# A change to a kernel

A Trainium2 kernel in Tile. Each change is traced through the code before it is run; then its result is given, and at the end why.

## The reference

~~~python
import jax, jax.numpy as jnp
from jax import lax
import numpy as np
D_MODEL = 1024
BATCH = 1
SEQ = 512
DEPTH = 2
N_A_LAYERS = DEPTH // 2
N_B_LAYERS = DEPTH - N_A_LAYERS
HG_EXPAND = 128
HG_HEADS = D_MODEL // HG_EXPAND
HG_DV = D_MODEL // HG_HEADS
HG_CHUNK = 32
ATT_HEAD_DIM = 64
ATT_Q_HEADS = D_MODEL // ATT_HEAD_DIM
ATT_KV_HEADS = 2
ATT_GROUP = ATT_Q_HEADS // ATT_KV_HEADS
WINDOW = 128
D_FF = 2816
CONV_WIDTH = 3
EPS = 1e-6
kernel_name = 'yoco_hgrn2_swa_sink_alibi_convffn'
F32 = jnp.float32
def rms_norm(x, g):
    xf = x.astype(F32)
    xf = xf * lax.rsqrt(jnp.mean(xf * xf, axis=-1, keepdims=True) + EPS)
    return (xf * g.astype(F32)).astype(x.dtype)
def alibi_slopes(n_heads):
    return jnp.asarray(2.0 ** (-8.0 * np.arange(1, n_heads + 1) / n_heads), F32)
def hgrn2_chunked(q, k, v, logf):
    b_, s_, h_, dk = q.shape
    dv = v.shape[-1]
    n_chunks = s_ // HG_CHUNK
    def to_chunks(t):
        return t.reshape(b_, n_chunks, HG_CHUNK, h_, t.shape[-1]).transpose(1, 0, 3, 2, 4)
    qc, kc, vc, gc = to_chunks(q), to_chunks(k), to_chunks(v), to_chunks(logf)
    causal = jnp.tril(jnp.ones((HG_CHUNK, HG_CHUNK), bool))[:, :, None]
    def step(state, inp):
        qb, kb, vb, gb = inp
        cum = jnp.cumsum(gb, axis=2)
        o_inter = jnp.einsum('bhtk,bhkv->bhtv', qb * jnp.exp(cum), state)
        rel = cum[:, :, :, None, :] - cum[:, :, None, :, :]
        decay = jnp.exp(jnp.where(causal, rel, -jnp.inf))
        scores = jnp.einsum('bhtk,bhsk,bhtsk->bhts', qb, kb, decay)
        o_intra = jnp.einsum('bhts,bhsv->bhtv', scores, vb)
        last = cum[:, :, -1:, :]
        new_state = (jnp.exp(last[:, :, 0, :])[..., None] * state
                     + jnp.einsum('bhsk,bhsv->bhkv', kb * jnp.exp(last - cum), vb))
        return new_state, o_inter + o_intra
    s0 = jnp.zeros((b_, h_, dk, dv), F32)
    _, o = lax.scan(step, s0, (qc, kc, vc, gc))
    return o.transpose(1, 0, 3, 2, 4).reshape(b_, s_, h_, dv)
def hgrn2_mixer(x, w_in, lower_bound, out_norm, w_out):
    b_, s_, _ = x.shape
    q, f, i, g = jnp.split(x @ w_in, 4, axis=-1)
    q = jax.nn.silu(q.astype(F32)) * HG_EXPAND ** -0.5
    forget = lower_bound + (1.0 - lower_bound) * jax.nn.sigmoid(f.astype(F32))
    logf = jnp.log(forget)
    k = 1.0 - forget
    heads = lambda t: t.reshape(b_, s_, HG_HEADS, -1)
    o = hgrn2_chunked(heads(q), heads(k), heads(i.astype(F32)), heads(logf))
    o = rms_norm(o, out_norm) * jax.nn.silu(heads(g.astype(F32)))
    return o.reshape(b_, s_, D_MODEL).astype(x.dtype) @ w_out
def shared_kv(h, kv_norm, w_kv):
    b_, s_, _ = h.shape
    k, v = jnp.split(rms_norm(h, kv_norm) @ w_kv, 2, axis=-1)
    return (k.reshape(b_, s_, ATT_KV_HEADS, ATT_HEAD_DIM),
            v.reshape(b_, s_, ATT_KV_HEADS, ATT_HEAD_DIM))
def swa_sink_attention(x, k, v, w_q, sinks, w_o):
    b_, s_, _ = x.shape
    nb = s_ // WINDOW
    q = (x @ w_q).reshape(b_, nb, WINDOW, ATT_KV_HEADS, ATT_GROUP, ATT_HEAD_DIM)
    def band(t):
        tb = t.reshape(b_, nb, WINDOW, ATT_KV_HEADS, ATT_HEAD_DIM)
        prev = jnp.pad(tb[:, :-1], ((0, 0), (1, 0), (0, 0), (0, 0), (0, 0)))
        return jnp.concatenate([prev, tb], axis=2)
    kb, vb = band(k), band(v)
    scores = jnp.einsum('bnqkgd,bnskd->bnkgqs', q.astype(F32), kb.astype(F32)) * ATT_HEAD_DIM ** -0.5
    q_idx = jnp.arange(WINDOW)[:, None] + WINDOW
    k_idx = jnp.arange(2 * WINDOW)[None, :]
    dist = q_idx - k_idx
    key_abs = (jnp.arange(nb) * WINDOW)[:, None] + jnp.arange(2 * WINDOW)[None, :] - WINDOW
    valid = ((dist >= 0) & (dist < WINDOW))[None] & (key_abs >= 0)[:, None, :]
    slopes = alibi_slopes(ATT_Q_HEADS).reshape(ATT_KV_HEADS, ATT_GROUP)
    scores = scores - slopes[:, :, None, None] * dist.astype(F32)
    scores = jnp.where(valid[None, :, None, None], scores, -jnp.inf)
    sink = sinks.astype(F32).reshape(ATT_KV_HEADS, ATT_GROUP)[None, None, :, :, None, None]
    m = jnp.maximum(jnp.max(scores, axis=-1, keepdims=True), sink)
    e = jnp.exp(scores - m)
    probs = e / (jnp.sum(e, axis=-1, keepdims=True) + jnp.exp(sink - m))
    out = jnp.einsum('bnkgqs,bnskd->bnqkgd', probs, vb.astype(F32))
    return out.reshape(b_, s_, ATT_Q_HEADS * ATT_HEAD_DIM).astype(x.dtype) @ w_o
def conv_ffn(x, w_up, conv_w, conv_b, w_down):
    s_ = x.shape[1]
    gate, val = jnp.split(x @ w_up, 2, axis=-1)
    gp = jnp.pad(gate, ((0, 0), (CONV_WIDTH - 1, 0), (0, 0)))
    conv = conv_b
    for j in range(CONV_WIDTH):
        conv = conv + conv_w[j] * gp[:, j:j + s_]
    return (jax.nn.silu(conv) * val) @ w_down
def setup_inputs(seed: int = 0) -> dict:
    key = jax.random.key(seed)
    ks = jax.random.split(key, 18)
    D = D_MODEL
    HQD = ATT_Q_HEADS * ATT_HEAD_DIM
    KVD = ATT_KV_HEADS * ATT_HEAD_DIM
    def w(k, shape, fan_in):
        return jax.random.normal(k, shape, F32) * fan_in ** -0.5
    def gain(k, shape):
        return 1.0 + 0.02 * jax.random.normal(k, shape, F32)
    return {
        'x': jax.random.normal(ks[0], (BATCH, SEQ, D), F32),
        'hg_norm': gain(ks[1], (N_A_LAYERS, D)),
        'hg_w_in': w(ks[2], (N_A_LAYERS, D, 4 * D), D),
        'hg_lb_logits': 0.1 * jax.random.normal(ks[3], (N_A_LAYERS + 1, D), F32),
        'hg_out_norm': gain(ks[4], (N_A_LAYERS, HG_DV)),
        'hg_w_out': w(ks[5], (N_A_LAYERS, D, D), D),
        'kv_norm': gain(ks[6], (D,)),
        'w_kv': w(ks[7], (D, 2 * KVD), D),
        'attn_norm': gain(ks[8], (N_B_LAYERS, D)),
        'attn_w_q': w(ks[9], (N_B_LAYERS, D, HQD), D),
        'attn_sinks': 0.5 * jax.random.normal(ks[10], (N_B_LAYERS, ATT_Q_HEADS), F32),
        'attn_w_o': w(ks[11], (N_B_LAYERS, HQD, D), HQD),
        'ffn_norm': gain(ks[12], (DEPTH, D)),
        'ffn_w_up': w(ks[13], (DEPTH, D, 2 * D_FF), D),
        'ffn_conv_w': w(ks[14], (DEPTH, CONV_WIDTH, D_FF), CONV_WIDTH),
        'ffn_conv_b': 0.02 * jax.random.normal(ks[15], (DEPTH, D_FF), F32),
        'ffn_w_down': w(ks[16], (DEPTH, D_FF, D), D_FF),
        'final_norm': gain(ks[17], (D,)),
    }
def reference(x, hg_norm, hg_w_in, hg_lb_logits, hg_out_norm, hg_w_out, kv_norm, w_kv,
              attn_norm, attn_w_q, attn_sinks, attn_w_o, ffn_norm, ffn_w_up, ffn_conv_w,
              ffn_conv_b, ffn_w_down, final_norm):
    lower_bounds = jnp.cumsum(jax.nn.softmax(hg_lb_logits.astype(F32), axis=0), axis=0)
    h = x
    k_sh, v_sh = None, None
    for layer in range(DEPTH):
        if layer < N_A_LAYERS:
            a = layer
            h = h + hgrn2_mixer(rms_norm(h, hg_norm[a]), hg_w_in[a], lower_bounds[a],
                                hg_out_norm[a], hg_w_out[a])
        else:
            bi = layer - N_A_LAYERS
            if bi == 0:
                k_sh, v_sh = shared_kv(h, kv_norm, w_kv)
            h = h + swa_sink_attention(rms_norm(h, attn_norm[bi]), k_sh, v_sh,
                                       attn_w_q[bi], attn_sinks[bi], attn_w_o[bi])
        h = h + conv_ffn(rms_norm(h, ffn_norm[layer]), ffn_w_up[layer], ffn_conv_w[layer],
                         ffn_conv_b[layer], ffn_w_down[layer])
    return rms_norm(h, final_norm)
_drawn_inputs = setup_inputs
def setup_inputs(seed=0):
    import zlib
    import numpy as np
    out = dict(_drawn_inputs(seed))
    spreads = {}
    factors = {'hg_norm': 2.838,
     'hg_lb_logits': 6.956,
     'hg_out_norm': 4.387,
     'kv_norm': 8.0,
     'attn_norm': 8.0,
     'attn_sinks': 89.925,
     'ffn_norm': 3.058,
     'ffn_conv_b': 4.302,
     'final_norm': 23.687}
    for name, (base, spread) in spreads.items():
        noise = np.random.default_rng([zlib.crc32(name.encode()), seed]).standard_normal(out[name].shape)
        drawn = base * np.exp(spread * noise) if base else spread * noise
        out[name] = __import__('jax').numpy.asarray(drawn.astype(out[name].dtype))
    for name, factor in factors.items():
        out[name] = (out[name] * factor).astype(out[name].dtype)
    return out
~~~

## The kernel

This version passes the check below.

~~~python
from contextlib import ExitStack
import numpy as np
import concourse.bass as bass
import concourse.tile as tile
from concourse import mybir
from concourse._compat import with_exitstack
F32 = mybir.dt.float32
F32R = mybir.dt.float32r
U8 = mybir.dt.uint8
AF = mybir.ActivationFunctionType
ALU = mybir.AluOpType
P = 128
D = 1024
S = 512
KT = D // P
NT = S // P
HEADS = 8
FF = 2816
FT = FF // P
EPS = 1e-6
QH = 16
HD = 64
BIG = 3.0e38
SLOPES = [float(np.float32(2.0 ** (-8.0 * (i + 1) / QH))) for i in range(QH)]
MASKS = ((1, 2, 0, 1), (2, 4, 0, 2), (4, 8, 2, 4), (4, 8, 0, 2), (8, 16, 0, 8), (16, 32, 8, 16),
         (16, 32, 0, 8))
V_HG, V_KV, V_AT, V_F0, V_F1, V_FIN, V_LB0, V_LB1 = (8 * i for i in range(8))
V_ON = 64
V_CW = 65
V_CB = V_CW + 2 * 3 * FT
V_SK = V_CB + 2 * FT
NV = V_SK + QH
WARM = 10
C_ID = 0
C_ONE = C_ID + P
C_DIST = C_ONE + P
NCON = C_DIST + 2 * P
@with_exitstack
def trunk(ctx: ExitStack, tc: tile.TileContext, xT, vec, w_qf, w_ig, w_ho, w_kv, w_q, w_o,
          w_up, w_dn, con, msk, out):
    nc = tc.nc
    V, A, G, PE = nc.vector, nc.scalar, nc.gpsimd, nc.tensor
    cpool = ctx.enter_context(tc.tile_pool(name="cpool", bufs=1))
    act = ctx.enter_context(tc.tile_pool(name="act", bufs=40))
    tmp = ctx.enter_context(tc.tile_pool(name="tmp", bufs=2))
    wraw = ctx.enter_context(tc.tile_pool(name="wraw", bufs=4))
    wsp = ctx.enter_context(tc.tile_pool(name="wsp", bufs=3))
    small = ctx.enter_context(tc.tile_pool(name="small", bufs=4))
    psm = ctx.enter_context(tc.tile_pool(name="psm", bufs=2, space=bass.MemoryType.PSUM))
    psa = ctx.enter_context(tc.tile_pool(name="psa", bufs=2, space=bass.MemoryType.PSUM))
    count = [0]
    def nm(s):
        count[0] += 1
        return f"{s}_{count[0]}"
    def slot(dt=F32):
        return act.tile([P, S], dt, tag="a", name=nm("a"))
    def work(tag, shape=(P, S), bufs=2, dt=F32):
        return tmp.tile(list(shape), dt, tag=tag, name=nm(tag), bufs=bufs)
    def mm_bank():
        return psm.tile([P, S], F32, tag="mm", name=nm("mm"))
    def bk_bank():
        return psm.tile([P, S], F32, tag="bk", name=nm("bk"))
    turn = [0]
    def any_bank():
        turn[0] += 1
        return mm_bank() if turn[0] % 2 else bk_bank()
    def aux_pair():
        return psa.tile([P, NT, 256], F32, tag="ax", name=nm("ax"))
    def aux_bank():
        return aux_pair()[:, 0:2].rearrange("p a b -> p (a b)")
    def weights(src, n, parts=1, before=lambda i: None):
        raw = wraw.tile([P, 1024], F32, tag="raw", name=nm("raw"))
        hi = wsp.tile([P, 1024], F32R, tag="whi", name=nm("whi"))
        lo = wsp.tile([P, 1024], F32R, tag="wlo", name=nm("wlo"))
        for i in range(parts):
            c = slice(i * n // parts, (i + 1) * n // parts)
            before(i)
            nc.sync.dma_start(raw[:, c], src[:, c])
            A.copy(hi[:, c], raw[:, c])
            V.tensor_tensor(lo[:, c], raw[:, c], hi[:, c].bitcast(F32), op=ALU.subtract)
        return hi, lo
    def three(ps, ah, al, bh, bl, first, last):
        PE.matmul(ps, ah, bh, start=first, stop=False)
        PE.matmul(ps, ah, bl, start=False, stop=False)
        PE.matmul(ps, al, bh, start=False, stop=last)
    h = cpool.tile([P, KT, S], F32, name="h")
    vecs = cpool.tile([P, NV], F32, name="vecs")
    cons = cpool.tile([P, NCON], F32, name="cons")
    masks = cpool.tile([P, len(MASKS), NT, 64], U8, name="masks")
    nc.sync.dma_start(vecs, vec)
    ident = cons[:, C_ID:C_ID + P]
    ones = cons[:, C_ONE:C_ONE + P]
    distm = cons[:, C_DIST:C_DIST + 2 * P]
    nhalf = cpool.tile([P, 4], F32, name="nhalf")
    G.memset(nhalf, -0.5)
    wz = work("qr", dt=F32R)
    G.memset(wz.bitcast(F32), 0.0)
    wp = mm_bank()
    for i in range(WARM):
        PE.matmul(wp, wz[:, 0:P], wz, start=True, stop=True)
    def col(c):
        return vecs[:, c:c + 1]
    class Norm:
        def __init__(self, gains):
            self.gains = gains
            self.xs = [[] for _ in gains]
            self.acc = None
        def feed(self, k, square=True):
            for i, g in enumerate(self.gains):
                hg = col(g + k)
                xh, xl = slot(F32R), slot(F32R)
                A.activation(xh, h[:, k], AF.Identity, scale=hg)
                V.scalar_tensor_tensor(xl, h[:, k], hg, xh.bitcast(F32), op0=ALU.mult,
                                       op1=ALU.subtract)
                self.xs[i].append((xh, xl))
            if square:
                self.square(k)
        def square(self, k):
            sq = work("acc", bufs=1) if k == 0 else work("kst")
            A.activation(sq, h[:, k], AF.Square)
            if k == 0:
                self.acc = sq
            else:
                G.tensor_tensor(self.acc, self.acc, sq, op=ALU.add)
        def early_square(self, k):
            if k < 4:
                sq = work("acc", bufs=1) if k == 0 else work("kst")
                G.tensor_tensor(sq, h[:, k], h[:, k], op=ALU.mult)
                if k == 0:
                    self.acc = sq
                else:
                    G.tensor_tensor(self.acc, self.acc, sq, op=ALU.add)
                return
            sq = work("state")
            A.activation(sq, h[:, k], AF.Square)
            if k == 4:
                self.late = sq
            else:
                V.tensor_tensor(self.late, self.late, sq, op=ALU.add)
            if k == KT - 1:
                V.tensor_tensor(self.acc, self.acc, self.late, op=ALU.add)
        def stats(self):
            ms = aux_bank()
            for t in range(NT):
                ts = slice(t * P, (t + 1) * P)
                PE.matmul(ms[:, t:t + 1], self.acc[:, ts], ones[:, 0:1], start=True, stop=True)
            var = small.tile([P, NT], F32, tag="var", name=nm("var"))
            V.tensor_scalar(var, ms[:, 0:NT], 1.0 / D, EPS, op0=ALU.mult, op1=ALU.add)
            self.tok = small.tile([P, NT], F32, tag="rtok", name=nm("rtok"), bufs=2)
            G.tensor_tensor(self.tok, var, nhalf, op=ALU.pow)
            dg = work("kst")
            for t in range(NT):
                V.tensor_scalar(dg[:, t * P:(t + 1) * P], ident, self.tok[:, t:t + 1], None,
                                op0=ALU.mult)
            ps = aux_bank()
            PE.matmul(ps, ones, dg, start=True, stop=True)
            self.bc = work("rbc")
            A.copy(self.bc, ps)
    def residual(ps, m, norm):
        V.tensor_tensor(h[:, m], h[:, m], ps, op=ALU.add)
        if norm is not None:
            norm.feed(m)
    def project(ps, src, xs, n=KT, first=True, last=True):
        hi, lo = weights(src, n * P)
        for k in range(n):
            ks = slice(k * P, (k + 1) * P)
            three(ps, hi[:, ks], lo[:, ks], *xs[k], first and k == 0, last and k == n - 1)
    norm = Norm([V_HG])
    lbe = small.tile([P, 2, HEADS], F32, tag="lbe", name="lbe", bufs=1)
    lbm = small.tile([P, HEADS], F32, tag="lbm", name="lbm", bufs=1)
    lb = small.tile([P, HEADS], F32, tag="lb", name="lb", bufs=1)
    omlb = small.tile([P, HEADS], F32, tag="omlb", name="omlb", bufs=1)
    def setup():
        mraw = work("qp", (P, S), 4)[:, 0:len(MASKS) * 64].rearrange("p (l t) -> p l t", t=64)
        nc.sync.dma_start(mraw, msk)
        for c in range(NT):
            V.tensor_copy(masks[:, :, c], mraw)
        l0, l1 = vecs[:, V_LB0:V_LB0 + 8], vecs[:, V_LB1:V_LB1 + 8]
        V.tensor_tensor(lbm, l0, l1, op=ALU.max)
        V.tensor_tensor(lbe[:, 0], l0, lbm, op=ALU.subtract)
        V.tensor_tensor(lbe[:, 1], l1, lbm, op=ALU.subtract)
        A.activation(lbe, lbe, AF.Exp)
        V.tensor_tensor(lbm, lbe[:, 0], lbe[:, 1], op=ALU.add)
        V.reciprocal(lbm, lbm)
        V.tensor_tensor(lb, lbe[:, 0], lbm, op=ALU.mult)
        V.tensor_scalar(omlb, lb, -1.0, 1.0, op0=ALU.mult, op1=ALU.add)
    def token_major(grp, gate, first=False):
        banks = [mm_bank().rearrange("p (t c) -> p t c", t=2) for _ in range(2)]
        for q in range(2):
            def arrive(i):
                if first:
                    k = 4 * q + i
                    nc.sync.dma_start(h[:, k], xT[:, k])
                    norm.feed(k, False)
                    if k < 4:
                        norm.early_square(k)
            hi, lo = weights(w_ig[grp * 2 + q], 1024, 4 if first else 1, arrive)
            if first and q == 1:
                nc.sync.dma_start(cons, con)
                for k in range(4, KT):
                    norm.early_square(k)
            for kk in range(4):
                k = 4 * q + kk
                xh, xl = norm.xs[0][k]
                ws = slice(kk * 256, (kk + 1) * 256)
                for t in range(NT):
                    ts = slice(t * P, (t + 1) * P)
                    ps = banks[t // 2][:, t % 2]
                    for i, (x, w) in enumerate(((xh, hi), (xh, lo), (xl, hi))):
                        PE.matmul(ps, x[:, ts], w[:, ws], start=k == 0 and t % 2 == 0 and i == 0,
                                  stop=k == KT - 1 and t % 2 == 1 and i == 2,
                                  skip_group_check=True)
        res = [slot().rearrange("p (t c) -> p t c", t=2) for _ in range(2)]
        if first:
            return lambda: token_out(res, banks, gate)
        return token_out(res, banks, gate)
    def token_out(res, banks, gate):
        for t in range(NT):
            r, ps = res[t // 2][:, t % 2], banks[t // 2][:, t % 2]
            rt = norm.tok[:, t:t + 1]
            if gate:
                sg = work("sgt", (P, 256))
                A.activation(sg, ps, AF.Sigmoid, scale=rt)
                V.scalar_tensor_tensor(r, ps, rt, sg, op0=ALU.mult, op1=ALU.mult)
            else:
                A.activation(r, ps, AF.Identity, scale=rt)
        return res
    def head_project(hd):
        if hd == 0:
            pair = aux_pair().rearrange("p (i a) b -> p i (a b)", i=2)
            psq, psf = pair[:, 0], pair[:, 1]
        else:
            psq, psf = mm_bank(), mm_bank()
        project(psq, w_qf[2 * hd], norm.xs[0])
        if hd == 0:
            norm.stats()
            vt[0] = vt[0]()
            setup()
        project(psf, w_qf[2 * hd + 1], norm.xs[0])
        qr, fr = work("qr"), work("fr")
        V.tensor_tensor(qr, psq, norm.bc, op=ALU.mult)
        V.tensor_tensor(fr, psf, norm.bc, op=ALU.mult)
        sq = work("sg")
        A.activation(sq, qr, AF.Sigmoid)
        A.activation(fr, fr, AF.Sigmoid)
        mv = work("mva", (P, NT, 192))
        chunks = lambda ap: ap.rearrange("p (c t) -> p c t", c=NT)
        G.tensor_tensor(mv[:, :, 0:P], chunks(qr), chunks(sq), op=ALU.mult)
        V.tensor_scalar(fr, fr, omlb[:, hd:hd + 1], lb[:, hd:hd + 1], op0=ALU.mult, op1=ALU.add)
        return mv, fr
    def front(hd, mv, f):
        ks = work("ks", (P, S), 4)
        qp = work("qp", (P, S), 4)
        st = work("st", (P, NT, P))
        stf = st.rearrange("p c t -> p (c t)")
        V.tensor_scalar(ks, f, -1.0, 1.0, op0=ALU.mult, op1=ALU.add)
        V.tensor_tensor(qp.rearrange("p (c t) -> p c t", c=NT), mv[:, :, 0:P],
                        f.rearrange("p (c t) -> p c t", c=NT), op=ALU.mult)
        def side(ap, b, odd):
            return ap.rearrange("p (n two b) -> p n two b", two=2, b=b)[:, :, odd]
        def packed(ap, i, b):
            return ap[:, :, i * 64:(i + 1) * 64].rearrange("p c (n b) -> p c n b", b=b)
        def chunked(ap):
            return ap.rearrange("p (c n) b -> p c n b", c=NT)
        def scores(width):
            ps = aux_pair()
            for c in range(NT):
                PE.matmul(ps[:, c, 0:width], ks[:, c * P:(c + 1) * P], mv[:, c, 0:width],
                          start=True, stop=True)
            return ps
        def merge(ps, i, b, m):
            V.copy_predicated(chunked(side(stf, b, 1)),
                              masks[:, m].rearrange("p c (n b) -> p c n b", b=b),
                              packed(ps, i, b))
        def total(n, tot, i):
            return tot[:, i::2].unsqueeze(2).broadcast_to([P, n, S // (2 * n)])
        def advance_q(b, tot):
            x = side(qp, b, 1)
            V.tensor_tensor(x, x, total(S // (2 * b), tot, 0), op=ALU.mult)
        def advance_k(b, tot):
            x = side(ks, b, 0)
            V.tensor_tensor(x, x, total(S // (2 * b), tot, 1), op=ALU.mult)
        def double(b, tot):
            n = S // (2 * b)
            nt = (work("tot", (P, 256), 4) if b < 64 else
                  small.tile([P, NT], F32, tag="dec", name=nm("dec")))
            V.tensor_tensor(nt[:, 0:n], tot[:, 0::2], tot[:, 1::2], op=ALU.mult)
            return nt[:, 0:n]
        A.copy(packed(mv[:, :, P:], 0, 1), chunked(side(qp, 1, 1)))
        ps = scores(192)
        advance_q(1, f)
        tot = double(1, f)
        advance_k(1, f)
        V.tensor_tensor(st, ps[:, :, 0:P], ident.unsqueeze(1).broadcast_to([P, NT, P]),
                        op=ALU.mult)
        merge(ps[:, :, P:], 0, 1, 0)
        for m, b in ((1, 2), (4, 8)):
            mv = work("mvb", (P, NT, 192))
            A.copy(packed(mv, 0, b), chunked(side(qp, b, 1)))
            advance_q(b, tot)
            tot2 = double(b, tot)
            A.copy(packed(mv, 1, 2 * b), chunked(side(qp, 2 * b, 1)))
            n4 = S // (4 * b)
            V.tensor_tensor(packed(mv, 2, 2 * b), chunked(side(qp, 2 * b, 1)),
                            chunked(tot[:, 1::4].unsqueeze(2).broadcast_to([P, n4, 2 * b])),
                            op=ALU.mult)
            ps = scores(192)
            advance_q(2 * b, tot2)
            advance_k(b, tot)
            advance_k(2 * b, tot2)
            tot = double(2 * b, tot2)
            merge(ps, 0, b, m)
            merge(ps, 1, 2 * b, m + 1)
            merge(ps, 2, 2 * b, m + 2)
        for b in (32, 64):
            ps = aux_bank()
            for i in range(64 // b):
                r = slice(2 * b * i, 2 * b * i + b)
                for c in range(NT):
                    o = c * P + 2 * b * i
                    PE.matmul(ps[r, c * b:(c + 1) * b], ks[:, o:o + b], qp[:, o + b:o + 2 * b],
                              start=True, stop=True)
                A.copy(st[r, :, 2 * b * i + b:2 * b * (i + 1)],
                       ps[r, 0:NT * b].rearrange("p (c b) -> p c b", c=NT))
            advance_q(b, tot)
            advance_k(b, tot)
            tot = double(b, tot)
        return ks, qp, st, tot
    def back(hd, parts, vt, gs):
        ks, qp, st, tot = parts
        hs = slice((hd % 2) * P, (hd % 2 + 1) * P)
        v = [vt[c // 2][:, c % 2, hs] for c in range(NT)]
        gate = [gs[c // 2][:, c % 2, hs] for c in range(NT)]
        cols = [slice(c * P, (c + 1) * P) for c in range(NT)]
        pt = bk_bank()
        for c in range(NT - 1):
            PE.transpose(pt[:, cols[c]], ks[:, cols[c]], ident)
        kst = work("kst")
        A.copy(kst[:, 0:3 * P], pt[:, 0:3 * P])
        po = bk_bank()
        for c in range(NT):
            PE.matmul(po[:, cols[c]], st[:, c], v[c], start=c == 0, stop=False,
                      skip_group_check=True)
        pk = bk_bank()
        for c in range(NT - 1):
            PE.matmul(pk[:, cols[c]], kst[:, cols[c]], v[c], start=True, stop=True)
        state = work("state")
        V.tensor_copy(state[:, 0:P], pk[:, 0:P])
        for c in range(1, NT - 1):
            V.scalar_tensor_tensor(state[:, cols[c]], state[:, cols[c - 1]], tot[:, c:c + 1],
                                   pk[:, cols[c]], op0=ALU.mult, op1=ALU.add)
        for c in range(1, NT):
            PE.matmul(po[:, cols[c]], qp[:, cols[c]], state[:, cols[c - 1]], start=False,
                      stop=c == NT - 1, skip_group_check=True)
        ss = small.tile([P, NT], F32, tag="ss", name=nm("ss"))
        sq = work("kst")
        for c in range(NT):
            A.activation(sq[:, cols[c]], po[:, cols[c]], AF.Square, accum_out=ss[:, c:c + 1])
        G.tensor_scalar(ss, ss, 1.0 / P, EPS * P, op0=ALU.mult, op1=ALU.add)
        rc = small.tile([P, NT], F32, tag="rc", name=nm("rc"))
        G.tensor_tensor(rc, ss, nhalf, op=ALU.pow)
        y = work("kst")
        for c in range(NT):
            V.scalar_tensor_tensor(y[:, cols[c]], po[:, cols[c]], rc[:, c:c + 1], gate[c],
                                   op0=ALU.mult, op1=ALU.mult)
        py = bk_bank()
        for c in range(NT):
            PE.transpose(py[:, cols[c]], y[:, cols[c]], ident)
        oh, ol = slot(F32R), slot(F32R)
        A.activation(oh, py, AF.Identity, scale=col(V_ON))
        V.scalar_tensor_tensor(ol, py, col(V_ON), oh.bitcast(F32), op0=ALU.mult,
                               op1=ALU.subtract)
        return oh, ol
    mixed, vt, gs, done = [], {}, {}, {}
    vt[0] = token_major(0, False, True)
    for hd in range(HEADS + 1):
        if hd < HEADS:
            qf = head_project(hd)
        grp = (hd + 1) // 2
        if hd % 2 == 0 and hd < HEADS:
            gs[grp] = token_major(4 + grp, True)
        elif hd % 2 and grp < 4:
            vt[grp] = token_major(grp, False)
        if hd < HEADS:
            done[hd] = front(hd, *qf)
        if hd:
            mixed.append(back(hd - 1, done[hd - 1], vt[(hd - 1) // 2], gs[(hd - 1) // 2]))
    def out_project(w, xs, nxt, groups):
        piece, m0 = 0, 0
        for banks in groups:
            n = len(banks)
            nk = 8 // n
            for p in range(n):
                hi, lo = weights(w[piece], 1024)
                piece += 1
                for kk in range(nk):
                    k = p * nk + kk
                    for i, ps in enumerate(banks):
                        ws = slice((kk * n + i) * P, (kk * n + i + 1) * P)
                        three(ps, hi[:, ws], lo[:, ws], *xs[k], k == 0, k == KT - 1)
            for i, ps in enumerate(banks):
                residual(ps, m0 + i, nxt)
            m0 += n
        for m in range(m0, KT):
            ps = any_bank()
            project(ps, w[m], xs)
            residual(ps, m, nxt)
    def aux_two():
        pair = aux_pair().rearrange("p (i a) b -> p i (a b)", i=2)
        return [pair[:, 0], pair[:, 1]]
    def hidden(l, j, norm):
        xs = norm.xs[0]
        pg, pv = any_bank(), any_bank()
        project(pg, w_up[l, 2 * j], xs)
        if j == 0:
            norm.stats()
        project(pv, w_up[l, 2 * j + 1], xs)
        gp = work("ks", (P, S + 2), 4)
        G.memset(gp[:, 0:2], 0.0)
        V.tensor_tensor(gp[:, 2:S + 2], pg, norm.bc, op=ALU.mult)
        cw = [col(V_CW + (l * 3 + i) * FT + j) for i in range(3)]
        c = work("qp", (P, S), 4)
        V.tensor_scalar(c, gp[:, 0:S], cw[0], col(V_CB + l * FT + j), op0=ALU.mult, op1=ALU.add)
        for i in (1, 2):
            V.scalar_tensor_tensor(c, gp[:, i:S + i], cw[i], c, op0=ALU.mult, op1=ALU.add)
        A.activation(c, c, AF.Silu)
        G.tensor_tensor(c, c, norm.bc, op=ALU.mult)
        V.tensor_tensor(c, pv, c, op=ALU.mult)
        uh, ul = slot(F32R), slot(F32R)
        A.copy(uh, c)
        V.tensor_tensor(ul, c, uh.bitcast(F32), op=ALU.subtract)
        return uh, ul
    def up(l, norm, j0, j1):
        return [hidden(l, j, norm) for j in range(j0, j1)]
    def down(l, hid, j0, nxt=None):
        n = len(hid)
        cut = n if n * P <= 1024 else (n + 1) // 2
        for m in range(KT):
            ps = any_bank()
            for a, b in ((0, cut), (cut, n)):
                if a < b:
                    project(ps, w_dn[l, m, :, (j0 + a) * P:(j0 + b) * P], hid[a:b], b - a,
                            a == 0, b == n)
            residual(ps, m, nxt)
    def down_out(l, hid, j0):
        n = len(hid) * P
        ws = []
        for m in range(KT):
            raw = wraw.tile([P, 1024], F32, tag="raw", name=nm("raw"))
            nc.sync.dma_start(raw[:, 0:n], w_dn[l, m, :, j0 * P:j0 * P + n])
            hi, lo = slot(F32R), slot(F32R)
            A.copy(hi[:, 0:n], raw[:, 0:n])
            V.tensor_tensor(lo[:, 0:n], raw[:, 0:n], hi[:, 0:n].bitcast(F32), op=ALU.subtract)
            ws.append((hi, lo))
        T = S // 2
        nt = T // P
        def feature(m, ts, st):
            hi, lo = ws[m]
            ps = any_bank()[:, 0:T]
            for k, (uh, ul) in enumerate(hid):
                ks = slice(k * P, (k + 1) * P)
                three(ps, hi[:, ks], lo[:, ks], uh[:, ts], ul[:, ts], k == 0, k == len(hid) - 1)
            hm = h[:, m, ts]
            V.tensor_tensor(hm, hm, ps, op=ALU.add)
            sq = work("kst" if m else st["tag"])[:, 0:T]
            A.activation(sq, hm, AF.Square)
            if m % 2 == 0:
                st["y"].append(slot().rearrange("p (i t) -> p i t", i=2))
            A.activation(st["y"][-1][:, m % 2], hm, AF.Identity, scale=col(V_FIN + m))
            if m == 0:
                st["acc"] = sq
            elif m < KT - 1:
                V.tensor_tensor(st["acc"], st["acc"], sq, op=ALU.add)
            st["last"] = sq
        def variance(st):
            ms = aux_bank()
            for t in range(nt):
                for i, x in enumerate((st["acc"], st["last"])):
                    PE.matmul(ms[:, t:t + 1], x[:, t * P:(t + 1) * P], ones[:, 0:1],
                              start=i == 0, stop=i == 1)
            var = small.tile([P, NT], F32, tag="var", name=nm("var"))
            V.tensor_scalar(var[:, 0:nt], ms[:, 0:nt], 1.0 / D, EPS, op0=ALU.mult, op1=ALU.add)
            G.tensor_tensor(var[:, 0:nt], var[:, 0:nt], nhalf[:, 0:nt], op=ALU.pow)
            st["dg"] = work("sg")[:, 0:T]
            for t in range(nt):
                V.tensor_scalar(st["dg"][:, t * P:(t + 1) * P], ident, var[:, t:t + 1], None,
                                op0=ALU.mult)
        def emit(ts, st):
            pb = aux_bank()[:, 0:T]
            PE.matmul(pb, ones, st["dg"], start=True, stop=True)
            bc = work("rbc")[:, 0:T]
            A.copy(bc, pb)
            for i, y in enumerate(st["y"]):
                eng, by = (G, bc) if i == 1 else (V, pb)
                eng.tensor_tensor(y, y, by.unsqueeze(1).broadcast_to([P, 2, T]), op=ALU.mult)
            for i in (0, 2, 1, 3):
                (nc.sync if i % 2 else A).dma_start(out[:, 2 * i:2 * i + 2, ts], st["y"][i])
        spans = [slice(0, T), slice(T, S)]
        first, second = {"y": [], "tag": "qr"}, {"y": [], "tag": "state"}
        for m in range(KT):
            feature(m, spans[0], first)
        for m in range(KT):
            feature(m, spans[1], second)
            if m == 1:
                variance(first)
            if m == 4:
                emit(spans[0], first)
        variance(second)
        emit(spans[1], second)
    nf = Norm([V_F0])
    out_project(w_ho, mixed, nf, ([mm_bank(), mm_bank()] + aux_two(), aux_two()))
    na = Norm([V_KV, V_AT])
    down(0, up(0, nf, 0, 11), 0)
    down(0, up(0, nf, 11, FT), 11, na)
    pk = any_bank()
    project(pk, w_kv[0], na.xs[0])
    na.stats()
    kf = work("fr")
    V.tensor_tensor(kf, pk, na.bc, op=ALU.mult)
    k_hi, k_lo, v_hi, v_lo = ([slot(F32R) for _ in range(2)] for _ in range(4))
    halves = [slice(0, HD), slice(HD, P)]
    for g in range(2):
        src = kf[halves[g]]
        own, other = halves[g], halves[1 - g]
        A.copy(k_hi[g][own], src)
        A.copy(k_hi[g][other], src)
        for dst in (own, other):
            V.tensor_tensor(k_lo[g][dst], src, k_hi[g][own].bitcast(F32), op=ALU.subtract)
    pv = any_bank()
    project(pv, w_kv[1], na.xs[0])
    vf = work("fr")
    V.tensor_tensor(vf, pv, na.bc, op=ALU.mult)
    for g in range(2):
        for x in (v_hi[g], v_lo[g]):
            G.memset(x.bitcast(F32), 0.0)
    pt = any_bank()
    for t in range(NT):
        ts = slice(t * P, (t + 1) * P)
        PE.transpose(pt[:, ts], vf[:, ts], ident)
    heads = lambda ap, g: ap.rearrange("p (t d) -> p t d", t=NT)[:, :, g * HD:(g + 1) * HD]
    for g in range(2):
        A.copy(heads(v_hi[g], g), heads(pt, g))
        V.tensor_tensor(heads(v_lo[g], g), heads(pt, g), heads(v_hi[g], g).bitcast(F32),
                        op=ALU.subtract)
    spans = [(n, P if n == 0 else 2 * P) for n in range(NT)]
    def queries(j, qs):
        pq = mm_bank()
        hi, lo = weights(w_q[j], 1024)
        for k in range(KT):
            ks = slice(k * P, (k + 1) * P)
            three(pq, hi[:, ks], lo[:, ks], *na.xs[1][k], k == 0, k == KT - 1)
            if k % 2 and k < KT - 1:
                yield
        qf = work("qr")
        V.scalar_tensor_tensor(qf, pq, HD ** -0.5, na.bc, op0=ALU.mult, op1=ALU.mult)
        qs += [work("sg", dt=F32R), work("state", dt=F32R)]
        for g in range(2):
            own, other = halves[g], halves[1 - g]
            A.copy(qs[g][own], qf[own])
            V.tensor_tensor(qs[g][other], qf[own], qs[g][own].bitcast(F32), op=ALU.subtract)
        yield
    class Rows:
        def __init__(self, j, g, qs):
            self.hd, self.g, self.qs = j + 8 * g, g, qs
            self.e = [work("ks", (P, 2, 2 * P), 4), work("qp", (P, 2, 2 * P), 4)]
        def span(self, n, w):
            return self.e[n // 2][:, n % 2, 2 * P - w:]
        def scores(self):
            self.bias = work("tot", (P, 2 * P), 4)
            G.tensor_scalar(self.bias, distm, -SLOPES[self.hd], 0.0, op0=ALU.mult, op1=ALU.add)
            self.sc = aux_pair()
            for n, w in spans:
                keys = slice((n + 1) * P - w, (n + 1) * P)
                for i, k in enumerate((k_hi[self.g], k_lo[self.g])):
                    PE.matmul(self.sc[:, n, 0:w], self.qs[self.g][:, n * P:(n + 1) * P],
                              k[:, keys], start=i == 0, stop=i == 1)
        def softmax(self):
            mx, den, es = (small.tile([P, NT], F32, tag=t, name=nm(t))
                           for t in ("mx", "den", "es"))
            sink = col(V_SK + self.hd)
            for n, w in spans:
                V.tensor_tensor_reduce(self.span(n, w), self.sc[:, n, 0:w],
                                       self.bias[:, 2 * P - w:], 1.0, -BIG, ALU.add, ALU.max,
                                       mx[:, n:n + 1])
            V.tensor_scalar(mx, mx, sink, -1.0, op0=ALU.max, op1=ALU.mult)
            A.activation(es, mx, AF.Exp, bias=sink)
            for n, w in spans:
                x = self.span(n, w)
                A.activation(x, x, AF.Exp, bias=mx[:, n:n + 1], accum_out=den[:, n:n + 1])
            V.tensor_tensor(den, den, es, op=ALU.add)
            V.reciprocal(den, den)
            for n, w in spans:
                x = self.span(n, w)
                G.tensor_scalar(x, x, den[:, n:n + 1], 0.0, op0=ALU.mult, op1=ALU.add)
        def turn(self, i):
            pt = bk_bank()
            width = (4 - i) * P
            for u in range(4 - i):
                n = 2 * i + (u + 1) // 2
                src = self.e[n // 2][:, n % 2, P:] if u % 2 == 0 else self.e[n // 2][:, n % 2, 0:P]
                PE.transpose(pt[:, u * P:(u + 1) * P], src, ident)
            eh = work("st" if i == 0 else "kst", dt=F32R)
            el = work("mva" if i == 0 else "fr", dt=F32R)
            A.copy(eh[:, 0:width], pt[:, 0:width])
            V.tensor_tensor(el[:, 0:width], pt[:, 0:width], eh[:, 0:width].bitcast(F32),
                            op=ALU.subtract)
            return eh, el
        def values(self, po, i, eh, el):
            vh, vl = v_hi[self.g], v_lo[self.g]
            for kb in range(2):
                b = 2 * i + kb
                w = P if b == NT - 1 else 2 * P
                src = slice(kb * 2 * P, kb * 2 * P + w)
                ws = slice(b * P, (b + 1) * P)
                for n3, (v, x) in enumerate(((vh, eh), (vh, el), (vl, eh))):
                    PE.matmul(po[:, b * P:b * P + w], v[:, ws], x[:, src],
                              start=self.g == 0 and b == 0 and n3 == 0,
                              stop=self.g == 1 and b == NT - 1 and n3 == 2,
                              skip_group_check=True)
    def step(gen):
        next(gen, None)
    def attend(rows, nxt, gen):
        a, b = rows
        for r in nxt:
            r.scores()
        step(gen)
        po = mm_bank()
        a0 = a.turn(0)
        a1 = a.turn(1)
        for r in nxt[:1]:
            r.softmax()
        step(gen)
        b0 = b.turn(0)
        a.values(po, 0, *a0)
        for r in nxt[1:]:
            r.softmax()
        step(gen)
        b1 = b.turn(1)
        a.values(po, 1, *a1)
        step(gen)
        b.values(po, 0, *b0)
        b.values(po, 1, *b1)
        oh, ol = slot(F32R), slot(F32R)
        A.copy(oh, po)
        V.tensor_tensor(ol, po, oh.bitcast(F32), op=ALU.subtract)
        return oh, ol
    mixed = []
    qs = [[] for _ in range(KT)]
    for j in range(2):
        for _ in queries(j, qs[j]):
            pass
    rows = [Rows(0, g, qs[0]) for g in range(2)]
    for r in rows:
        r.scores()
        r.softmax()
    for j in range(KT):
        gen = queries(j + 2, qs[j + 2]) if j + 2 < KT else iter(())
        nxt = [Rows(j + 1, g, qs[j + 1]) for g in range(2)] if j + 1 < KT else []
        mixed.append(attend(rows, nxt, gen))
        rows = nxt
    nf = Norm([V_F1])
    out_project(w_o, mixed, nf, (aux_two() + aux_two(), [mm_bank(), mm_bank()]))
    down(1, up(1, nf, 0, 10), 0)
    hid = [up(1, nf, 10, 18), up(1, nf, 18, FT)]
    down(1, hid[0], 10)
    down_out(1, hid[1], 18)
def _pieces(w):
    k, n = w.shape
    return np.ascontiguousarray(
        w.reshape(k // P, P, n // P, P).transpose(2, 1, 0, 3).reshape(n // P, P, k))
def _out_pieces(w):
    t = w.reshape(KT, P, D)
    a = t[:, :, :512].reshape(4, 2, P, 512).transpose(0, 2, 1, 3).reshape(4, P, D)
    b = t[:, :, 512:768].reshape(2, 4, P, 256).transpose(0, 2, 1, 3).reshape(2, P, D)
    return np.concatenate([a, b, _pieces(w)[6:]])
def _constants():
    con = np.zeros((P, NCON), np.float32)
    con[:, C_ID:C_ID + P] = np.eye(P, dtype=np.float32)
    con[:, C_ONE:C_ONE + P] = 1.0
    dist = np.arange(P)[:, None] + P - np.arange(2 * P)[None, :]
    con[:, C_DIST:] = np.where((dist >= 0) & (dist < P), dist, BIG)
    msk = np.zeros((P, len(MASKS), 64), np.float32)
    s = np.arange(P)[:, None]
    t = np.arange(64)[None, :]
    for i, (b, b2, lo, hi) in enumerate(MASKS):
        msk[:, i] = (s // b2 == t // b) & (s % b2 >= lo) & (s % b2 < hi)
    return con, msk
def _layout(x, hg_norm, hg_w_in, hg_lb_logits, hg_out_norm, hg_w_out, kv_norm, w_kv, attn_norm,
            attn_w_q, attn_sinks, attn_w_o, ffn_norm, ffn_w_up, ffn_conv_w, ffn_conv_b,
            ffn_w_down, final_norm):
    cols = lambda v: v.reshape(-1, P).T
    vec = np.concatenate(
        [cols(hg_norm[0]), cols(kv_norm), cols(attn_norm[0]), cols(ffn_norm[0]),
         cols(ffn_norm[1]), cols(final_norm), cols(hg_lb_logits[0]), cols(hg_lb_logits[1]),
         cols(hg_out_norm[0]), cols(ffn_conv_w.reshape(-1)), cols(ffn_conv_b.reshape(-1)),
         np.broadcast_to(attn_sinks[0][None, :], (P, QH))], axis=1)
    w_in = hg_w_in[0]
    qf = np.stack([_pieces(w_in[:, :D]), _pieces(w_in[:, D:2 * D])], axis=1).reshape(16, P, D)
    ig = (w_in[:, 2 * D:].reshape(2, 4, P, 8, 256).transpose(3, 0, 2, 1, 4).reshape(16, P, 1024))
    perm = np.concatenate([np.r_[j * HD:(j + 1) * HD, (j + 8) * HD:(j + 9) * HD]
                           for j in range(8)])
    up = [np.stack([_pieces(w[:, :FF]), _pieces(w[:, FF:])], axis=1).reshape(2 * FT, P, D)
          for w in ffn_w_up]
    dn = [_pieces(w) for w in ffn_w_down]
    con, msk = _constants()
    arrays = dict(
        xT=x[0].T.reshape(KT, P, S).transpose(1, 0, 2), vec=vec, w_qf=qf, w_ig=ig,
        w_ho=_out_pieces(hg_w_out[0]), w_kv=_pieces(w_kv), w_q=_pieces(attn_w_q[0][:, perm]),
        w_o=_out_pieces(attn_w_o[0][perm]), w_up=np.stack(up), w_dn=np.stack(dn), con=con, msk=msk)
    return {k: np.ascontiguousarray(v) for k, v in arrays.items()}
def kernel(**inputs):
    import concourse.bacc as bacc
    from concourse.bass_utils import run_bass_kernel_spmd
    arrays = _layout(**{k: np.asarray(v) for k, v in inputs.items()})
    nc = bacc.Bacc("TRN2", target_bir_lowering=False, num_devices=1)
    args = {k: nc.dram_tensor(f"in_{k}_dram", a.shape, mybir.dt.from_np(a.dtype),
                              kind="ExternalInput").ap() for k, a in arrays.items()}
    out = nc.dram_tensor("out_0_dram", (P, KT, S), F32, kind="ExternalOutput").ap()
    with tile.TileContext(nc) as tc:
        trunk(tc, out=out, **args)
    r = run_bass_kernel_spmd(nc, [{f"in_{k}_dram": a for k, a in arrays.items()}], core_ids=[0])
    got = r.results[0]["out_0_dram"]
    return np.ascontiguousarray(got.transpose(1, 0, 2).reshape(D, S).T)[None]
~~~

## The check

Each version is built for the chip and then run in the instruction-level simulator with its race detector on. The run must end, and the outputs must be finite and agree with the reference within bounds. A version can fail by a data race, a semaphore race, a deadlock, NaN or inf, wrong values, a read of memory that it has not written, or a refusal by the build. The simulator fills memory that was never written with NaN and refuses most reads of bytes that still belong to an earlier tile. Tile gives a tile its slot at its first write; tiles of one tag take their slots in the order in which the code first writes them, while other ready work may be reordered; a deadlock over slots is found when the kernel is built. The race detector takes semaphore waits and drains, with what follows from them, as order. Queue order serves between TensorE's matmuls and transposes, except in the row-tile case below; on another engine it does not order a compute instruction's write after an earlier compute instruction's read, whatever the distance. It also counts as data races, when nothing orders them, two engines on one PSUM bank and 32-partition quadrant, reads included; two matmuls from different row tiles of one tiling mode into one bank and quadrant; and two Pool instructions in which different Q7 cores both read or both write the same 16 partitions, the cores being counted from each operand's start partition. A wait on an engine's compute instruction covers its earlier compute instructions. Most reads of SBUF or PSUM bytes last written under another tensor's name are refused, padding included.

## Change 1, to the kernel above

~~~diff
--- before.py
+++ after.py
@@ -225,7 +225,7 @@
             else:
                 A.activation(r, ps, AF.Identity, scale=rt)
         return res
-    def head_project(hd):
+    def head_project(hd, between):
         if hd == 0:
             pair = aux_pair().rearrange("p (i a) b -> p i (a b)", i=2)
             psq, psf = pair[:, 0], pair[:, 1]
@@ -236,6 +236,7 @@
             norm.stats()
             vt[0] = vt[0]()
             setup()
+        between()
         project(psf, w_qf[2 * hd + 1], norm.xs[0])
         qr, fr = work("qr"), work("fr")
         V.tensor_tensor(qr, psq, norm.bc, op=ALU.mult)
@@ -363,9 +364,12 @@
         for c in range(NT):
             V.scalar_tensor_tensor(y[:, cols[c]], po[:, cols[c]], rc[:, c:c + 1], gate[c],
                                    op0=ALU.mult, op1=ALU.mult)
+        return y
+    def finish(y):
         py = bk_bank()
         for c in range(NT):
-            PE.transpose(py[:, cols[c]], y[:, cols[c]], ident)
+            cs = slice(c * P, (c + 1) * P)
+            PE.transpose(py[:, cs], y[:, cs], ident)
         oh, ol = slot(F32R), slot(F32R)
         A.activation(oh, py, AF.Identity, scale=col(V_ON))
         V.scalar_tensor_tensor(ol, py, col(V_ON), oh.bitcast(F32), op0=ALU.mult,
@@ -373,9 +377,13 @@
         return oh, ol
     mixed, vt, gs, done = [], {}, {}, {}
     vt[0] = token_major(0, False, True)
+    ys = []
+    def flush():
+        while ys:
+            mixed.append(finish(ys.pop(0)))
     for hd in range(HEADS + 1):
         if hd < HEADS:
-            qf = head_project(hd)
+            qf = head_project(hd, flush)
         grp = (hd + 1) // 2
         if hd % 2 == 0 and hd < HEADS:
             gs[grp] = token_major(4 + grp, True)
@@ -384,7 +392,9 @@
         if hd < HEADS:
             done[hd] = front(hd, *qf)
         if hd:
-            mixed.append(back(hd - 1, done[hd - 1], vt[(hd - 1) // 2], gs[(hd - 1) // 2]))
+            ys.append(back(hd - 1, done[hd - 1], vt[(hd - 1) // 2], gs[(hd - 1) // 2]))
+        if hd == HEADS:
+            flush()
     def out_project(w, xs, nxt, groups):
         piece, m0 = 0, 0
         for banks in groups:
~~~

### Trace

1. The diff, in its order.
 - `head_project(hd, between)`: one more parameter, a callable.
 - `between()` sits after `project(psq, ...)` and the `hd == 0` block, before `project(psf, ...)`.
 - `back` now ends with `return y`, a `kst` tile [128, 512] F32. The tail becomes `finish(y)`: one `bk` bank `py`, four transposes, two `a` slots `oh`, `ol`. It uses a local `cs` instead of `cols`.
 - `ys` and `flush()` are new. `flush` pops from the front and appends to `mixed`.
 - The loop passes `flush` to `head_project`, appends to `ys` instead of `mixed`, and flushes after `back` when `hd == HEADS`.

2. Names and operands. `finish` uses `bk_bank`, `ident`, `slot`, `A`, `V`, `col`, all in `trunk`'s scope; `cs` is built inside the loop, so the lost `cols` is not needed. `flush` and `ys` are bound before the loop. `mixed` is rebound to `[]` for attention later, and a closure would then see the new list, but the last `flush()` runs at `hd == 8`, before that line. `py` is PSUM F32, `y` and `ident` are SBUF F32, as the old transposes had. Nothing new for the hardware rules.

3. Which y is finished where?
 - hd=0: `ys` is empty, `between()` does nothing; no `back`.
 - hd=1: `ys` is empty at `between()`; `back(0)` leaves [y0].
 - hd=2: `between()` finishes y0; `back(1)` leaves [y1].
 - hd=5: `between()` finishes y3; `back(4)` leaves [y4].
 - hd=7: `between()` finishes y5; `back(6)` leaves [y6].
 - hd=8: `head_project` is not called, so y6 is still pending when `back(7)` runs; `ys` becomes [y6, y7], and the final `flush` finishes y6, then y7.
 `mixed` gets eight pairs in the order 0..7, so `out_project` reads `xs[k]` for the right head. Values are unchanged: the same y, the same gain column.

4. The `kst` tag, `bufs=2`, in the middle trips. `back(1)` first writes kst, sq, y. y1 then lives through `project(psq)` of trip 3. Does anything else take `kst` before its transposes? `token_major`, `token_out`, `front` and `head_project` take other tags; `norm.stats()` takes `kst` for `dg`, but only at hd=0, when `ys` is empty. So finish(y1) is written before kst of `back(2)`. That closes trips 1 to 7.

5. The last trip needs more care: y6 holds one `kst` slot while `back(7)` first writes kst7, sq7 and y7. Suppose slots were handed out in strict rotation: kst6=0, sq6=1, y6=0, kst7=1, sq7=0. Then sq7 waits for y6's readers, the transposes into py6. The `bk` order is pt7, po7, pk7, py6, py7; by rotation pt7=0, po7=1, pk7=0, py6=1, so py6 waits for po7, po7 is read by the y7 instructions, those need rc7, and rc7 needs the sums that the sq7 instructions write. That would be a cycle and a deadlock. The question is whether slots rotate.

6. The unmodified, passing code answers it. In `early_square`, k=4 takes `work("state")` as `self.late`, kept until k=7's `V.tensor_tensor(self.acc, self.acc, self.late, ...)`. Meanwhile k=5, 6 and 7 each take another `state` tile, with `bufs=2`. Under rotation sq6 would take late's slot, while late's last reader comes after the add of sq7, whose slot follows sq6's: a deadlock in a version that is stated to pass. So a new tile takes whichever slot is free, and late keeps one slot while sq5, sq6, sq7 share the other. The cycle of step 5 is not established by rotation and must be retried with free slots.

7. Retry at hd=8.
 - `kst`: y6 holds A. kst7 takes B once sq6 has gone. It is read by the `pk[...]` matmuls, then B is free. sq7 takes B, four `A.activation(..., AF.Square, accum_out=...)` write it and nobody reads it, then B is free. y7 takes B. None of these needs A.
 - `bk`: pt7 takes one bank and goes after `A.copy(kst[:, 0:3 * P], pt...)`. po7 holds the other until y7. pk7 takes pt7's, and is released by the `state` copy and the two scalar_tensor_tensor lines. py6 takes pk7's bank: its transposes need only y6 and `ident`. `oh6` and `ol6` free it, and py7 takes it or po7's.
 If kst7's slot had been A instead, the picture is the same, as y6 holds only one of the two. No wait closes into a cycle, even if py6 runs early or late.

8. `bk` in the middle trips. Old order: pt, po, pk, py, then the next pt. New order: pk(hd-1), py(hd-1) in the next `head_project`, then pt(hd). No other `bk` user lies between, since `head_project` and `token_major` take `mm_bank()`. The tag order is the same, and at most po and one other are live.

9. Could the transposes in the middle of `head_project` block the PE queue in a circle? They wait for y(hd-2), which depends on po, the gate in `gs`, rc and the `back` of the previous trip, all earlier in the code. `psq` holds one `mm` bank across the flush and needs nothing from it; `psf` takes the other, freed by earlier `token_out`. No later instruction feeds y. Closed.

10. Slots of tag `a`, 40 of them. Tag order: formerly vt[1], oh0, ol0, gs[1]; now oh0, ol0 are written in trip 2 before gs[1], the same order. The late finishing only defers slots. Near the peak of trip 6: 16 for `norm.xs`, at most 12 of mixed, and vt[2], gs[2], vt[3], gs[3] for 8, in all 36. At hd=8 the 16 norm slots are released by `head_project(7)`, so oh6 to ol7 fit. Closed.

11. Inputs held longer. y already contains the gate and `rc`; `finish` reads only y, so `vt`, `gs`, `po`, `ss` and `rc` are released as before. The `rc` and `ss` pools are not stretched. After the loop, `nf.feed` takes `kst` through `square(k)` for k>0; by then y6 and y7 have their transposes earlier in the code, so the slots come free.

12. Races. y is written by V and read by PE, py is written by PE and read by A and V; all are tile accesses that the framework tracks, so the deferred reads get waits. The two readers of one py bank are the same instructions as before, and the Trainium skill's PSUM page says that two engines on one bank and quadrant collide, reads included; the framework serialises such pairs in one tensor. py and `psq` are separate tiles in separate banks, so transposes between two accumulation groups clear no bits of `psq`, whose group is already complete anyway.

13. Weighing. No name, value, order or space fault remains. The riskiest new access is y6, live across the three `kst` first writes of `back(7)` with two slots; it closes because kst7, sq7 and y7 can reuse the other slot in turn, as `self.late` with `work("state")` shows to be allowed. The forecast is a pass, with a leftover risk of a slot deadlock in that last trip.

Verdict before the run: it passes the check (chance of passing: 90 in 100).

### Result

The version passed the check.

## Why change 1 passed

A near version gave wrong values:

~~~text
output 0 (1, 512, 1024): relative error 1.055e+00 (under 2e-2 is asked for); farthest at (0, 25, 202): -78.68055725097656 for 40.748779296875
~~~

From that version to this one:

~~~diff
--- before.py
+++ after.py
@@ -381,5 +381,5 @@
     def flush():
         while ys:
-            mixed.append(finish(ys.pop()))
+            mixed.append(finish(ys.pop(0)))
     for hd in range(HEADS + 1):
         if hd < HEADS:
~~~

The easiest place to break is the order in which `finish` fills `mixed`. `out_project` pairs `*xs[k]` with the k-th block of 128 rows of the weights packed in `w_ho`, so entry k must be head k; this rule comes from the code.

For trips hd = 2 to 7, `between()` finds one pending `y`, so either end of the list serves. At hd == HEADS `head_project` is not called. `back(7)` is appended while y6 still waits, and the final `flush()` meets [y6, y7]. `ys.pop(0)` takes y6 first and gives `mixed` the heads 0 to 7.

The near version's `ys.pop()` takes y7 first. Entry 6 is then head 7, entry 7 is head 6, and each meets the other's rows of `w_ho`. Every value stays finite and every access ordered, so the message is "relative error 1.055e+00". Only this two-element flush can tell the two lines apart.

The same trip holds y6 in one of the two `kst` slots while `kst`, `sq` and `y` of `back(7)` are first written. They can take the other slot in turn, and the build found no cycle. `y` already carries `gate` and `rc`, so the delay needs no other buffer.

On a chip. No chip run of this version is shown, and a pass in the simulator leaves that open.

The trace in hindsight. The forecast was right. Step 3 decided it: it recounted the trips, found [y6, y7] at the last flush, and showed that popping from the front keeps heads 0..7 in order, which is just what the near version lost. Step 5's deadlock was a stated supposition about rotating slots; step 6 withdrew it through `self.late`, and step 7 recounted the last trip with free slots. The pass settles the leftover doubt of step 13, a slot deadlock at hd == 8. No step rested on left-out lines.

To carry over. When a change defers work through a pending list, find the trip on which the list holds more than one entry, and check that the pop order matches the index by which the results are later consumed.
